# A change to a kernel

A Trainium2 kernel in Tile for eight cores. Each change is traced through the code before it is run; then its result is given, and at the end why.

## The inputs

From the reference program:

~~~python
D_MODEL = 1024
BATCH = 1
SEQ = 512
DEPTH = 1
GRID_W = 64
CTX_LEN = 256
HEAD_DIM = 64
A_HEADS = 4
A_KV_HEADS = 2
A_WIDTH = A_HEADS * HEAD_DIM
A_KV_WIDTH = A_KV_HEADS * HEAD_DIM
HY_WIDTH = 256
HY_ORDER = 2
HY_IN = (HY_ORDER + 1) * HY_WIDTH
HY_BANDS = 16
HY_EMB_DIM = 1 + 2 * HY_BANDS
HY_HIDDEN = 64
HY_FILTER_CH = 2 * HY_ORDER * HY_WIDTH
HY_FAST_DECAY = 0.3
HY_SLOW_DECAY = 1.5
HY_TARGET = 1e-2
D_HEADS = 4
D_VALUE_DIM = 2 * HEAD_DIM
D_WIDTH = D_HEADS * D_VALUE_DIM
D_QK_WIDTH = D_HEADS * 2 * HEAD_DIM
MIX_WIDTH = A_WIDTH + HY_WIDTH + D_WIDTH
IN_SPLITS = (A_WIDTH, A_WIDTH + A_KV_WIDTH, A_WIDTH + 2 * A_KV_WIDTH, A_WIDTH + 2 * A_KV_WIDTH + HY_IN, A_WIDTH + 2 * A_KV_WIDTH + HY_IN + D_QK_WIDTH, A_WIDTH + 2 * A_KV_WIDTH + HY_IN + 2 * D_QK_WIDTH)
IN_WIDTH = A_WIDTH + 2 * A_KV_WIDTH + HY_IN + 2 * D_QK_WIDTH + D_WIDTH
D_FF = 2816
ROPE_THETA = 10000.0
Q_BLOCK = 128
EPS = 1e-6
kernel_name = 'hybrid_parallel_heads_flow_block'
~~~

The reference program's inputs, by name, type and shape, before any split over the cores:

~~~text
x: bfloat16 [1, 512, 1024]
c: bfloat16 [1, 1024]
ctx: bfloat16 [1, 256, 1024]
c_ctx: bfloat16 [1024]
norm1_g: bfloat16 [1, 1024]
norm2_g: bfloat16 [1, 1024]
w_mod: bfloat16 [1, 1024, 6144]
b_mod: bfloat16 [1, 6144]
w_in: bfloat16 [1, 1024, 2816]
qn_a: bfloat16 [1, 64]
kn_a: bfloat16 [1, 64]
qn_d: bfloat16 [1, 64]
kn_d: bfloat16 [1, 64]
lam_q1: bfloat16 [1, 64]
lam_k1: bfloat16 [1, 64]
lam_q2: bfloat16 [1, 64]
lam_k2: bfloat16 [1, 64]
hy_conv_w: bfloat16 [1, 3, 768]
hy_conv_b: bfloat16 [1, 768]
hy_fw1: bfloat16 [1, 33, 64]
hy_fb1: bfloat16 [1, 64]
hy_fw2: bfloat16 [1, 64, 64]
hy_fb2: bfloat16 [1, 64]
hy_fw3: bfloat16 [1, 64, 1024]
hy_fb3: bfloat16 [1, 1024]
hy_freq: bfloat16 [1, 64]
hy_bias: bfloat16 [1, 2, 256]
g_out: bfloat16 [1, 1024]
w_out: bfloat16 [1, 1024, 1024]
w_up: bfloat16 [1, 1024, 5632]
ffn_conv_w: bfloat16 [1, 3, 2816]
ffn_conv_b: bfloat16 [1, 2816]
w_down: bfloat16 [1, 2816, 1024]
~~~

## The kernel

This version passes the check below. Parts that the changes do not touch are left out, as marked.

~~~python
import math
import ml_dtypes
import numpy as np
import concourse.bass as bass
from concourse import mybir
F32 = mybir.dt.float32
F32R = mybir.dt.float32r
BF16 = mybir.dt.bfloat16
ACT = mybir.ActivationFunctionType
ALU = mybir.AluOpType
AX = mybir.AxisListType
EPS = 1e-6
GROUPS = [list(range(8))]
ALL = ("core_a", "core_b", "hbm")
def input_shard_spec():
    return {
        "x": (None, ALL, None),
        "ctx": (None, ALL, None),
        "norm2_g": (None, ALL),
        "hy_bias": (None, None, ALL),
        "w_out": (None, None, ALL),
        "ffn_conv_w": (None, None, ALL),
        "ffn_conv_b": (None, ALL),
        "w_down": (None, ALL, None),
    }
def _tables():
# ... lines 27 to 38 left out
    dft = np.stack([np.cos(th), np.sin(th)], 1).astype(ml_dtypes.bfloat16)
# ... lines 40 to 47 left out
    ident = np.eye(128, dtype=np.float32)
    L = np.zeros((128, 128), np.float32)
# ... lines 50 to 61 left out
def kernel(tc, ins, outs):
# ... lines 63 to 75 left out
    V, S, G, T, Q = nc.vector, nc.scalar, nc.gpsimd, nc.tensor, nc.sync
# ... lines 77 to 82 left out
    ):
        REG = {}
        top = [0]
        def tl(name, shape, dt=F32, on=None, at=0):
            size = int(np.prod(shape[1:])) * (2 if dt == BF16 else 4)
            size = (size + 31) // 32 * 32
            if on is None:
                off = top[0]
                top[0] += size
                REG[name] = (off, size)
            else:
                off = REG[on][0] + at
                assert at + size <= REG[on][1], (name, on, at, size, REG[on])
                REG[name] = (off, size)
            return sb.tile(shape, dt, name=name, offset=off)
        def tmp(tag, shape, dt=F32, bufs=None):
            nb = {"f512": 4, "k0": 2, "sq": 2, "rk": 1, "jk": 1}.get(tag, bufs)
            return wk.tile(shape, dt, name=tag, tag=tag, **({"bufs": nb} if nb else {}))
        def psw(shape=(128, 1024), dt=F32):
            return pw.tile(list(shape), dt, name="w", tag="w")
        def psb(shape=(128, 512), dt=F32):
            return pb.tile(list(shape), dt, name="b", tag="b")
        def mm(o, l, r, st=True, sp=True):
            T.matmul(o, l, r, start=st, stop=sp)
        xt = tl("xt", [96, 1024], BF16)
        Q.dma_start(out=xt[0:64, :], in_=ins["x"][0])
        G.dma_start(out=xt[64:96, :], in_=ins["ctx"][0])
        v1 = tl("v1", [72, 128], BF16)
        S.dma_start(out=v1[0:8, :], in_=ins["c"][0].rearrange("(k p) -> k p", p=128))
        S.dma_start(out=v1[8:16, :], in_=ins["c_ctx"][:].rearrange("(k p) -> k p", p=128))
        ident_t = tl("ident_t", [128, 128], BF16)
        Q.dma_start(out=ident_t[:], in_=id_d[:, :])
        ident = ident_t[:]
        S.dma_start(out=v1[16:24, :], in_=ins["norm1_g"][0].rearrange("(k p) -> k p", p=128))
        S.dma_start(out=v1[24:72, :], in_=ins["b_mod"][0].rearrange("(k p) -> k p", p=128))
# ... lines 118 to 122 left out
        wi = tl("wi", [128, 8, 672], BF16)
        def lw(c0, n, off):
            Q.dma_start(out=wi[:, :, c0:c0 + n], in_=win[:, bass.ds(off, n)].rearrange("(k p) n -> p k n", p=128))
        v4 = tl("v4", [3, 64], BF16)
        G.dma_start(out=v4[0:1, :], in_=ins["hy_fb1"][:, :])
        G.dma_start(out=v4[1:2, :], in_=ins["hy_fb2"][:, :])
        G.dma_start(out=v4[2:3, :], in_=ins["hy_freq"][:, :])
        fw1b = tl("fw1b", [33, 64], BF16)
        G.dma_start(out=fw1b[:], in_=ins["hy_fw1"][0])
        zt = tl("zt", [128, 512], F32)
        G.dma_start(out=zt[0:33, :], in_=z_d[:, :])
        fw2b = tl("fw2b", [64, 64], BF16)
        G.dma_start(out=fw2b[:], in_=ins["hy_fw2"][0])
        v2 = tl("v2", [20, 128], BF16)
        G.dma_start(out=v2[0:1, :].rearrange("p (a n) -> p a n", a=2), in_=ins["kn_d"][:, :].unsqueeze(1).to_broadcast([1, 2, 64]))
        G.dma_start(out=v2[1:2, 0:64], in_=ins["qn_a"][:, :])
        G.dma_start(out=v2[1:2, 64:128], in_=ins["kn_a"][:, :])
        G.dma_start(out=v2[2:3, :].rearrange("p (a n) -> p a n", a=2), in_=ins["qn_d"][:, :].unsqueeze(1).to_broadcast([1, 2, 64]))
# ... lines 141 to 173 left out
        u0 = tl("u0", [96, 514])
        V.memset(u0[:, 0:1], 0.0)
        V.memset(u0[:, 513:514], 0.0)
        def vec_t(src, r, w, name):
            p = psb([128, 128], BF16)
            T.transpose(p[0:w, 0:r], src, ident[0:r, 0:r])
            o = tl(name, [w, r], F32)
            V.tensor_copy(o[:], p[0:w, 0:r])
            return o
# ... lines 183 to 212 left out
        EA = tl("EA", [128, 8, 6])
        XL = tl("XL", [128, 8, 512], BF16)
        XX = tl("XX", [128, 8, 256], BF16)
# ... lines 216 to 248 left out
        dft = tl("dft", [128, 4, 2, 512], BF16)
# ... lines 250 to 282 left out
        V.tensor_scalar(frq[:], v4T[:, 2:3], 1.0 / (2 * math.pi), None, op0=ALU.mult)
        def sine(dst, ps, bias):
            u = tmp("f512", [128, 512])
            u = u[0:64]
            V.tensor_scalar(u[:], ps, bias, frq[:], op0=ALU.add, op1=ALU.mult)
            n = tmp("f512", [128, 512])
            n = n[0:64]
            V.tensor_scalar(n[:], u[:], 12582912.0, None, op0=ALU.add)
            V.tensor_scalar(n[:], n[:], 12582912.0, None, op0=ALU.subtract)
            V.tensor_tensor(u[:], u[:], n[:], op=ALU.subtract)
            S.activation(dst, u[:], ACT.Sin, scale=6.2831850)
# ... lines 294 to 300 left out
        gcos, Lg = [], []
        def table(name, src):
            o = tl(name, [128, 512])
            ov = o[:].rearrange("p (r c) -> p r c", r=8)
            G.tensor_tensor(ov, src[:, 0:8].unsqueeze(2).to_broadcast([128, 8, 64]), src[:, 8:72].unsqueeze(1).to_broadcast([128, 8, 64]), op=ALU.add)
            return o
# ... lines 307 to 320 left out
        WH = tl("WH", [128, 8, 672], BF16)
        WL = tl("WL", [128, 8, 384], BF16)
        CH = tl("CH", [128, 8, 448], BF16)
        CL = tl("CL", [128, 8, 256], BF16)
# ... lines 325 to 339 left out
        def diag(j):
            G.tensor_tensor(rdg[:, j], identf[0:96, 0:96].unsqueeze(1).to_broadcast([96, 8, 96]), EA[0:96, :, 4 + j:5 + j].to_broadcast([96, 8, 96]), op=ALU.mult)
# ... lines 342 to 350 left out
        rb = tl("rb", [128, 768])
        b2T, qT, kT = tl("b2T", [128, 768], F32R), tl("qT", [128, 256], F32R), tl("kT", [128, 768], F32R)
        def proj(p, c0, n, lat, ctx, ks, last=None):
            for k in ks:
                mm(p[:, 0:n], WH[:, k, c0:c0 + 128], lat(k), k == 0, False)
                mm(p[:, 0:n], WL[:, k, c0 - 96:c0 + 32], lat(k), False, False)
                if ctx:
                    mm(p[:, 512:768], CH[:, k, c0 - 224:c0 - 96], ctx(k), k == 0, False)
                    mm(p[:, 512:768], CL[:, k, c0 - 224:c0 - 96], ctx(k), False, False)
            if last is not None:
                mm(p[:, 0:n], brow[:, c0:c0 + 128], last, False, True)
                if ctx:
                    mm(p[:, 512:768], brow[:, c0:c0 + 128], ri[:, 512:768], False, True)
        def unmix(dst, p, m, copy):
            pv = p[0:m].rearrange("p (b q) t -> p b q t", b=2)
            for d0, d1, t0, t1 in ((0, 512, 0, 64), (512, 768, 64, 96)):
                copy(dst[:, d0:d1].rearrange("p (b q t) -> p b q t", b=2, q=4), pv[:, :, :, t0:t1])
        def bias_rows(c0, n):
            p = psb()
            for k in range(8):
                mm(p[0:4, 0:n], sh4[:, k].rearrange("p v h -> p (v h)"), wi[:, k, c0:c0 + n], k == 0, k == 7)
            V.tensor_copy(brow[:, c0:c0 + n], p[0:4, 0:n])
        def evac(p, n):
            k0 = tmp("k0", [128, 768], F32R)
            V.tensor_copy(k0[:, 0:n], p[:, 0:n])
            sq = tmp("sq", [128, 768], F32R)
            S.activation(sq[:, 0:n], p[:, 0:n], ACT.Square)
            return k0, sq
        def norm_pe(j, k0, sq, n, nl, rel, rec):
            psx = psb()
            mm(psx[:, 0:nl], Lg[j][:], k0[:, 0:nl])
            pss = psw()
            mm(pss[:, 0:nl], bones[:], sq[:, 0:nl], True, False)
            mm(pss[:, 0:nl], onesr[0:4, :], rel, False, True)
            if n > nl:
                mm(pss[:, nl:n], bones[:], sq[:, nl:n], True, False)
                mm(pss[:, nl:n], onesr[0:4, :], rec, False, True)
            return psx, pss
        def norm_ew(j, k0, psx, pss, n, nl, gc, sn, dst):
            k0f = k0[:].bitcast(F32)
            rk = tmp("rk", [128, 768])
            S.activation(rk[:, 0:n], pss[:, 0:n], ACT.Ln, scale=1.0 / 64)
            S.activation(rk[:, 0:n], rk[:, 0:n], ACT.Exp, scale=-0.5)
            t1 = tmp("f512", [128, 512])
            sh = lambda a: a if nl == 512 else a.rearrange("p (t c) -> p t c", t=2)
            G.tensor_tensor(sh(t1[:, 0:nl]), sh(k0f[:, 0:nl]), gc, op=ALU.mult)
            t2 = tmp("f512", [128, 512])
            V.tensor_tensor(sh(t2[:, 0:nl]), sh(psx[:, 0:nl]), sn, op=ALU.mult)
            V.tensor_tensor(t2[:, 0:nl], t2[:, 0:nl], t1[:, 0:nl], op=ALU.add)
# ... lines 400 to 402 left out
        def unmix(dst, p, b, m, copy):
            for d0, t0, nt in ((0, 0, 64), (512, 64, 32)):
                copy(dst[:, d0 + 4 * nt * b:d0 + 4 * nt * (b + 1)].rearrange("p (q t) -> p q t", q=4), p[0:m, :, t0:t0 + nt])
        p0, p1 = psw(), psw()
        proj(p0, 352, 512, lat, ctx, range(0, 8))
        for b in range(2):
# ... lines 409 to 412 left out
        re = tl("re", [4, 768], F32R)
        S.activation(re[:], ri[:].bitcast(F32), ACT.Square, scale=math.sqrt(32 * EPS))
        proj(p1, 224, 512, lat, ctx, range(0, 2))
        proj(p0, 352, 512, lat, ctx, (), ri[:, 0:512])
        e0 = evac(p0, 768)
        for k in range(8):
            S.activation(WH[:, k, 480:672], wi[:, k, 480:672], ACT.Copy, scale=am[:, k, 0:1])
        proj(p1, 224, 512, lat, ctx, range(2, 4))
        p_mlp2 = psb()
# ... lines 422 to 428 left out
        S.preload_act_table_set("natural_log_exp_and_others")
        norm_ew(0, e0[0], *n0, 768, 512, gcos[0][:], sint[:], kT)
        e1 = evac(p1, 768)
        fw3f = tl("fw3f", [65, 128])
# ... lines 433 to 436 left out
        hf = tl("hf", [128, 4, 4, 32], on="xt")
        V.tensor_tensor(hf[:], pf[:].rearrange("p t (g c) -> p t g c", g=4), dec[:].unsqueeze(2).to_broadcast([128, 4, 4, 32]), op=ALU.mult)
        ha = tl("ha", [128, 512], F32R, on="wmA", at=0)
        S.activation(ha[:], hf[:].rearrange("p t g c -> p (t g c)"), ACT.Abs)
        bias_rows(0, 224)
        pq = psb()
        def own(ap):
            return ap.rearrange("p (t c) -> p t c", t=2)[:, :, bass.ds(half * 128, 128)]
        qlat = lambda k: XL[:].rearrange("p r (t k) -> p (r t) k", k=8).rearrange("p (t c) k -> p t c k", t=2)[:, :, bass.ds(half * 128, 128), k]
        proj(pq, 96, 256, qlat, None, range(0, 8), own(ri[:, 0:512]))
        n1 = norm_pe(1, *e1, 768, 512, re[:, 0:512], re[:, 512:768])
        e2 = evac(pq, 256)
        norm_ew(1, e1[0], *n1, 768, 512, gcos[1][:], sint[:], b2T)
        qaT = tl("qaT", [128, 256], F32R)
        V.tensor_copy(qaT[64:128, :].rearrange("p (t c) -> p t c", t=2), own(b2T[0:64, 0:512].bitcast(F32)))
        pn = psb()
        mm(pn[:], onesr[:], ha[:])
# ... lines 454 to 457 left out
        G.memset(hf[0:1, 0, 2:4, :], 0.0)
        hpm = tl("hpm", [128, 4, 2, 64], BF16, on="wmA", at=2048)
        hfv = hf[:].rearrange("p t (d o) c -> p t d (o c)", d=2)
        G.tensor_tensor(hpm[:, :, 0, :], hfv[:, :, 0, :], hfv[:, :, 1, :], op=ALU.add)
        G.tensor_tensor(hpm[:, :, 1, :], hfv[:, :, 0, :], hfv[:, :, 1, :], op=ALU.subtract)
        rotn = tl("rotn", [128, 2, 4, 64], on="h1")
        G.tensor_tensor(rotn[:], rot[:].unsqueeze(3).to_broadcast([128, 2, 4, 64]), hn[:].unsqueeze(1).unsqueeze(1).to_broadcast([128, 2, 4, 64]), op=ALU.mult)
        for b in range(2):
            pr = psb([128, 4, 96])
            mm(pr[:], onesr[0:96, :], rdg[:, 0, 4 * b:4 * b + 4, :].rearrange("p r t -> p (r t)"))
            unmix(rb, pr, b, 128, lambda o, i: S.activation(o, i, ACT.Copy))
        for k in range(8):
            S.activation(CH[:, k, 256:448], wi[:, k, 480:672], ACT.Copy, scale=am[:, k, 1:2])
        bias_rows(480, 192)
        wdn = tl("wdn", [128, 3, 1024], BF16, on="rdg")
        Q.dma_start(out=wdn[:, 0:2, :], in_=ins["w_down"][0, 0:256, :].rearrange("(k p) n -> p k n", p=128))
        Q.dma_start(out=wdn[0:96, 2, :], in_=ins["w_down"][0, 256:352, :])
        vt = tl("vt", [128, 6, 192], BF16)
        def vproj(i):
            p = psb()
            for k in range(8):
                mm(p[:, 0:192], xl[:, i * 128:(i + 1) * 128, k] if i < 4 else xx[:, i * 128 - 512:i * 128 - 384, k], WH[:, k, 480:672] if i < 4 else CH[:, k, 256:448], k == 0, False)
            mm(p[:, 0:192], ri[:, i * 128:(i + 1) * 128], brow[:, 480:672], False, True)
            S.activation(vt[:, i, :], p[:, 0:192], ACT.Copy, scale=r6[:, i:i + 1])
        vproj(0)
        n2 = norm_pe(2, *e2, 256, 256, own(re[:, 0:512]), None)
# ... lines 484 to 491 left out
        for a in range(2):
            p = psb([128, 4, 128])
            for f in range(4):
                for k in range(4):
                    mm(p[:, f, :], dft[:, k, a, f * 128:(f + 1) * 128], hpm[:, k, :, :].rearrange("p a b -> p (a b)"), k == 0, k == 3)
            kc.append(p)
        Kr = tl("Kr", [128, 4, 64])
        Ki = tl("Ki", [128, 4, 64])
        ka = tl("ka", [128, 4, 64], on="h2f", at=0)
        kb = tl("kb", [128, 4, 64], on="h2f", at=1024)
        V.tensor_tensor(Kr[:], kc[0][:, :, 0:64], rotn[:, 0], op=ALU.mult)
        V.tensor_tensor(Ki[:], kc[0][:, :, 64:128], rotn[:, 1], op=ALU.mult)
        V.tensor_tensor(ka[:], kc[1][:, :, 0:64], rotn[:, 1], op=ALU.mult)
        V.tensor_tensor(kb[:], kc[1][:, :, 64:128], rotn[:, 0], op=ALU.mult)
        G.tensor_tensor(Kr[:], Kr[:], ka[:], op=ALU.add)
        G.tensor_tensor(Kr[:], Kr[:], hb5[:].unsqueeze(1).to_broadcast([128, 4, 64]), op=ALU.add)
        G.tensor_tensor(Ki[:], Ki[:], kb[:], op=ALU.subtract)
        def scores(q, k):
            p = psw()
            mm(p[:, 0:512], q, k[:, 0:512])
            mm(p[:, 512:768], q, k[:, 512:768])
            ng = tmp("ng", [128, 1], bufs=4)
            V.tensor_reduce(ng[:], p[:, 0:768], axis=AX.X, op=ALU.max, negate=True)
            pr = tmp("pr", [128, 768], BF16)
            rsum = tmp("rsum", [128, 1], bufs=4)
            S.activation(pr[:], p[:, 0:768], ACT.Exp, bias=ng[:], accum_out=rsum[:])
            return pr, rsum
        def probs_t(pr):
            pt = psb([128, 6, 128], BF16)
            for i in range(6):
                T.transpose(pt[:, i, :], pr[:, i * 128:(i + 1) * 128], ident)
            ptb = tmp("ptb", [128, 6, 128], BF16)
            V.tensor_copy(ptb[:, 0:3], pt[:, 0:3])
            S.activation(ptb[:, 3:6], pt[:, 3:6], ACT.Copy)
            return ptb
        def values(ptb, rsum, vcols, nv):
            po = psb()
            for i in range(6):
                mm(po[:, 0:nv], ptb[:, i, :], vt[:, i, vcols:vcols + nv], i == 0, i == 5)
            rc = tmp("rc", [128, 1], bufs=4)
            V.reciprocal(rc[:], rsum[:])
            return po, rc
        yd = tl("yd", [128, 2, 128], BF16)
        ya = tl("ya", [128, 2, 64], BF16)
# ... lines 536 to 539 left out
        def out_a(t, po, rc):
            oa = tmp("oa", [128, 64])
            V.tensor_scalar(oa[:], po[:, 0:64], rc[:], None, op0=ALU.mult)
            jk = tmp("jka", [128, 64])
            S.activation(jk[:], oa[:], ACT.Square, accum_out=sx[:, t:t + 1])
            G.tensor_copy(ya[:, t, :], oa[:])
        def out_d0(po0, rc0):
            od = tmp("od", [128, 128])
            V.tensor_scalar(od[:], po0[:, 0:128], rc0[:], None, op0=ALU.mult)
            return od
        def out_d1(t, od, po1, rc1):
            c1 = tmp("c1", [128, 1])
            V.tensor_tensor(c1[:], rc1[:], nlam[:], op=ALU.mult)
            V.scalar_tensor_tensor(od[:], po1[:, 0:128], c1[:], od[:], op0=ALU.mult, op1=ALU.add)
            jk = tmp("jkd", [128, 128])
            S.activation(jk[:], od[:], ACT.Square, accum_out=ssd[:, t:t + 1])
            rd = tmp("rd", [128, 1])
            S.activation(rd[:], ssd[:, t:t + 1], ACT.Ln, scale=1.0 / 128, bias=epst[:])
            S.activation(rd[:], rd[:], ACT.Exp, scale=-0.5)
            return lambda: V.tensor_scalar(yd[:, t, :], od[:], rd[:], None, op0=ALU.mult)
        def conv_in(o, src):
            p = psb([128, 2, 4, 32])
            for a in range(2):
                for f in range(4):
                    for k in range(4):
                        mm(p[:, a, f, :], dft[:, k, a, f * 128:(f + 1) * 128], src[:, k, :], k == 0, k == 3)
            k0, k1 = o * 32, (o + 1) * 32
            y1 = tmp("y1", [128, 2, 4, 32])
            V.tensor_tensor(y1[:], p[:], Kr[:, :, k0:k1].unsqueeze(1).to_broadcast([128, 2, 4, 32]), op=ALU.mult)
            y2 = tmp("y2", [128, 2, 4, 32])
            V.tensor_tensor(y2[:], p[:], Ki[:, :, k0:k1].unsqueeze(1).to_broadcast([128, 2, 4, 32]), op=ALU.mult)
            y = tmp("yy", [128, 2, 4, 32], BF16)
            V.tensor_tensor(y[:, 0], y1[:, 0], y2[:, 1], op=ALU.add)
            V.tensor_tensor(y[:, 1], y1[:, 1], y2[:, 0], op=ALU.subtract)
            return y
        def conv_out(y, gate, dst):
            q = psb([128, 4, 32])
            for t in range(4):
                for a in range(2):
                    for f in range(4):
                        mm(q[:, t, :], dft[:, f, a, t * 128:(t + 1) * 128], y[:, a, f, :], a == 0 and f == 0, a == 1 and f == 3)
            V.tensor_tensor(dst, q[:], gate, op=ALU.mult)
        tq = lambda t: slice(t * 128, (t + 1) * 128)
        unit_a = lambda t: scores(qaT[64:128, tq(t)], b2T[64:128, :])
        unit_d = lambda t, c: scores(qT[64 * c:64 * c + 64, tq(t)], kT[64 * c:64 * c + 64, :])
        a0 = unit_a(0)
        v3T = vec_t(v3[:], 8, 96, "v3T")
        ph = psb()
        for k in range(8):
            mm(ph[0:96, :], WH[:, k, 0:96], lat(k), k == 0, False)
        mm(ph[0:96, :], brow[:, 0:96], ri[:, 0:512], False, True)
        a1 = unit_a(1)
        V.tensor_tensor(u0[:, 1:513], ph[0:96, :], rb[0:96, 0:512], op=ALU.mult)
        u1 = tl("u1", [96, 512], on="zt")
        S.activation(u1[:], u0[:, 1:513], ACT.Identity, scale=v3T[:, 1:2], bias=v3T[:, 3:4])
        ta0 = probs_t(a0[0])
        d00 = unit_d(0, 0)
        V.scalar_tensor_tensor(u1[:], u0[:, 0:512], v3T[:, 0:1], u1[:], op0=ALU.mult, op1=ALU.add)
        ub = tl("ub", [96, 512], BF16, on="wmA", at=3072)
        V.scalar_tensor_tensor(ub[:], u0[:, 2:514], v3T[:, 2:3], u1[:], op0=ALU.mult, op1=ALU.add)
        pa0 = values(ta0, a0[1], 0, 64)
        ta1 = probs_t(a1[0])
# ... lines 602 to 604 left out
        for i in range(4):
            T.transpose(put[:, i, :], ub[:, i * 128:(i + 1) * 128], ident[0:96, 0:96])
        ut = tl("ut", [128, 4, 96], BF16)
        V.tensor_copy(ut[:], put[:])
# ... lines 609 to 624 left out
        pd0 = values(td0, d00[1], 64, 128)
        v2T = vec_t(v2[:], 20, 128, "v2T")
        v5T = vec_t(v5[:], 8, 128, "v5T")
        V.tensor_scalar(v2T[:, 16:20], v2T[:, 16:20], 0.8, None, op0=ALU.mult)
        G.tensor_tensor(woD[:], woD[:], v2T[:, 16:20].unsqueeze(2).to_broadcast([128, 4, 128]), op=ALU.mult)
        for h in range(2):
            G.tensor_tensor(woX[:, h], woX[:, h], v5T[:].unsqueeze(2).to_broadcast([128, 8, 128]), op=ALU.mult)
        wsum = tl("wsum", [128, 3])
        V.tensor_tensor(wsum[:, 0:2], v2T[:, 4:6], v2T[:, 6:8], op=ALU.add)
        V.tensor_tensor(wsum[:, 0:2], wsum[:, 0:2], v2T[:, 8:10], op=ALU.add)
        V.tensor_tensor(wsum[0:96, 2:3], v3T[:, 4:5], v3T[:, 5:6], op=ALU.add)
        V.tensor_tensor(wsum[0:96, 2:3], wsum[0:96, 2:3], v3T[:, 6:7], op=ALU.add)
        pB = psb([128, 4, 2])
        for j in range(4):
# ... lines 639 to 655 left out
        EX = tl("EX", [128, 8, 7])
        EYX = tl("EYX", [128, 8, 256], BF16, on="wi", at=0)
        EYD = [tl("EYD%d" % t, [128, 8, 128], BF16, on="wi", at=4096 + 2048 * t) for t in range(2)]
        ES = [tl("ES%d" % t, [128, 8, 2]) for t in range(2)]
        EH = [tl("EH%d" % t, [128, 8, 256], BF16, on="WH", at=4096 * t) for t in range(2)]
        ED = [tl("ED0", [128, 8, 256], BF16, on="wmB", at=0), tl("ED1", [128, 8, 257], BF16, on="dft", at=0)]
        EO = [tl("EO0", [128, 2, 8, 128], BF16, on="XX", at=0), tl("EO1", [128, 2, 8, 128], BF16, on="wmB", at=4096)]
        EL = tl("EL", [1, 8, 128], BF16)
# ... lines 664 to 666 left out
        for t in range(2):
            T.transpose(pY[0:64, t * 128:(t + 1) * 128], ya[:, t, :], ident)
        for i in range(4):
            r0 = 64 + 32 * (i % 2)
            c0 = 128 * (i // 2)
            T.transpose(pY[r0:r0 + 32, c0:c0 + 128], yhb[:, i, :], ident, tile_position=(0, r0))
        S.activation(yX[:], pY[:], ACT.Copy)
        with tc.collective(replica_groups=GROUPS, shared_outs=[EX[:], EYX[:], EL[:]] + [e[:] for p in (EYD, ES, EH, ED, EO) for e in p], sems=13) as cc:
            sems = list(cc.sems)
            def gather(dst, src, pat="R p f -> S p R f", how="repeat"):
                s = sems.pop()
                inc = cc.remote_dma_broadcast_einops(dst, src, remote_sem=s, **{how: pat})
                cc.wait_inc(s, inc, acquire=[dst])
            def turn_d(t):
                p = psb([128, 128], BF16)
                T.transpose(p[:], yd[:, t, :], ident)
                return p
            def send_d(t, p):
                V.tensor_copy(yD[:, t * 128:(t + 1) * 128], p[:])
                gather(EYD[t][:], yD[:, t * 128:(t + 1) * 128])
            gather(EX[:], sx[:])
            gather(EYX[:], yX[:])
            r8 = tl("r8", [128, 2, 4])
            YX = [tl("YX%d" % t, [128, 8, 128], BF16, on="CH", at=3072 + 2048 * t) for t in range(2)]
            def scales():
                V.tensor_reduce(r8[:, :, 0:2], EX[:, :, 0:2].rearrange("p (a h) j -> p j h a", h=2), axis=AX.X, op=ALU.add)
                V.tensor_reduce(r8[:, :, 2:4], EX[:, :, 2:6].rearrange("p r (j g) -> p j g r", j=2), axis=AX.X, op=ALU.add)
                S.activation(r8[:], r8[:], ACT.Ln, scale=1.0 / 256, bias=epst[:])
                S.activation(r8[:], r8[:], ACT.Exp, scale=-0.5)
            def diag8(t, eng):
                d8 = tl("d8%d" % t, [128, 4, 128], BF16, on="CH", at=1024 * t)
                eng.tensor_tensor(d8[:], ident.unsqueeze(1).to_broadcast([128, 4, 128]), r8[:, t, :].unsqueeze(2).to_broadcast([128, 4, 128]), op=ALU.mult)
                return d8
            def rows8(t, d8):
                p = psb()
                for h in range(2):
                    o = p[:, h * 128:(h + 1) * 128]
                    mm(o, masks[:, 0, :], d8[:, h, :], True, False)
                    mm(o, masks[:, 1, :], d8[:, 2, :], False, False)
                    mm(o, masks[:, 2, :], d8[:, 3, :], False, True)
                MB = tl("MB%d" % t, [128, 256], BF16, on="CH", at=2048 + 512 * t)
                S.activation(MB[:], p[:, 0:256], ACT.Copy)
                return MB
            def scaled(t, MB, aa=range(4)):
                EYv = EYX[:].rearrange("p (a h) (t f) -> p a h t f", h=2, t=2)[:, :, :, t, :]
                Yv = YX[t][:].rearrange("p (a h) f -> p a h f", h=2)
                for a in aa:
                    V.tensor_tensor(Yv[:, a], EYv[:, a], MB[:].rearrange("p (h f) -> p h f", h=2), op=ALU.mult)
            a2 = tl("a2", [128, 1])
            g2d = tl("g2d", [128, 128], BF16)
            identr = tl("identr", [128, 128], F32R)
            x1T = tl("x1T", [128, 512], F32R, on="CL", at=0)
            sq2 = tl("sq2", [128, 512], F32R, on="CL", at=2048)
            xg = tl("xg", [128, 512], BF16, on="WL", at=0)
            r2 = tl("r2", [128, 2, 2])
            d4 = tl("d4", [128, 4, 128], F32R, on="wmA", at=0)
            r2b = tl("r2b", [128, 512], on="wi", at=8192)
            def mix(t):
                px = psw([128, 2, 512])
                for r in range(8):
                    for g in range(2):
                        mm(px[:, g, 0:128], woX[:, g, r, :], YX[t][:, r, :], r == 0, False)
                for g in range(2):
                    for d in range(4):
                        mm(px[:, g, 0:128], woD[:, d, :], EYD[t][:, 2 * d + g, :], False, d == 3)
                return px
            def stream(t, px):
                c = slice(256 * t, 256 * t + 256)
                V.scalar_tensor_tensor(x1T[:, c].rearrange("p (g r q) -> p g r q", g=2, r=2), px[:, :, 0:128].rearrange("p g (r q) -> p g r q", r=2), mB[:, 0:1], xl[:, c, bass.ds(pid, 1)].rearrange("p (g r q) o -> p g r (q o)", g=2, r=2), op0=ALU.mult, op1=ALU.add)
                x1f = x1T[:, c].bitcast(F32)
                V.tensor_scalar(xg[:, c], x1f, a2[:], None, op0=ALU.mult)
                S.activation(sq2[:, c], x1f, ACT.Square)
                gather(EH[t][:], xg[:, c])
            def squares(t):
                p2 = psb([128, 2, 2])
                for i in range(2):
                    mm(p2[:, i, :], sq2[:, 256 * t + i * 128:256 * t + (i + 1) * 128], onesr[:, 0:2])
                s2t = tmp("s2t", [128, 2])
                V.tensor_copy(s2t[:], p2[:, :, 0])
                gather(ES[t][:], s2t[:])
            def token_scale(t):
                V.tensor_reduce(r2[:, t, :], ES[t][:].rearrange("p r j -> p j r"), axis=AX.X, op=ALU.add)
                S.activation(r2[:, t, :], r2[:, t, :], ACT.Ln, scale=1.0 / 1024, bias=epst[:])
                S.activation(r2[:, t, :], r2[:, t, :], ACT.Exp, scale=-0.5)
                for i in range(2):
                    V.tensor_scalar(d4[:, 2 * t + i, :], identf, r2[:, t, i:i + 1], None, op0=ALU.mult)
            def token_rows(t):
                p = psb()
                for i in range(2):
                    mm(p[:, i * 128:(i + 1) * 128], onesr[:], d4[:, 2 * t + i, :])
                S.activation(r2b[:, 256 * t:256 * t + 256], p[:, 0:256], ACT.Copy)
            blk = [(0, 128), (128, 128), (256, 96)]
            wcol = {0: (v2T, 4, 6, 8, 10), 1: (v2T, 5, 7, 9, 11), 2: (v3T, 4, 5, 6, 7)}
            act = tl("act", [128, 3, 512], BF16, on="WL", at=2048)
            As = [tl("As%d" % b, [128, 514], on=o) for b, o in enumerate(("b2T", "kT", "rb"))]
            Vs = [tl("Vs%d" % b, [128, 512], on=o) for b, o in enumerate(("sint", "gcos0", "gcos1"))]
            sv = tl("sv", [128, 6])
            cb = tl("cb", [128, 3])
            dn = [tl("dn0", [128, 8, 256], BF16, on="wi", at=0), tl("dn1", [128, 8, 257], BF16, on="wi", at=4096)]
            fb = tl("fb", [128, 4, 128], BF16, on="h1")
            fl = tl("fl", [1, 128], BF16)
            def shifts_pe():
                sh = tl("shb", [128, 8, 2], BF16)
                V.tensor_copy(sh[:, :, 0], EX[:, :, 6])
                V.tensor_tensor(sh[:, :, 1], EX[:, :, 6], sh[:, :, 0], op=ALU.subtract)
                p = psb([128, 6, 2])
                for b, (c0, n) in enumerate(blk):
                    for j in range(2):
                        for k in range(8):
                            mm(p[0:n, 2 * b + j, :], wup[:, k, 352 * j + c0:352 * j + c0 + n], sh[:, k, :], k == 0, k == 7)
                return p
            def shifts_ew(p):
                V.tensor_reduce(sv[:, 0:4], p[:, 0:4, :], axis=AX.X, op=ALU.add)
                V.tensor_reduce(sv[0:96, 4:6], p[0:96, 4:6, :], axis=AX.X, op=ALU.add)
                V.tensor_tensor(cb[:, 0:2], wsum[:, 0:2], sv[:, 0:4:2], op=ALU.mult)
                V.tensor_tensor(cb[:, 0:2], cb[:, 0:2], v2T[:, 10:12], op=ALU.add)
                V.scalar_tensor_tensor(cb[0:96, 2:3], wsum[0:96, 2:3], sv[0:96, 4:5], v3T[:, 7:8], op0=ALU.mult, op1=ALU.add)
                for b, (c0, n) in enumerate(blk):
                    S.activation(As[b][0:n, 0:514:513], sv[0:n, 2 * b:2 * b + 1].to_broadcast([n, 2]), ACT.Copy, scale=-1.0)
            def up(t, b):
                c0, n = blk[b]
                p = psb()
                for j in range(2):
                    for k in range(8):
                        mm(p[0:n, 256 * j:256 * j + 256], wup[:, k, 352 * j + c0:352 * j + c0 + n], EH[t][:, k, :], k == 0, k == 7)
                return p
            def glu(t, b, p, before=None):
                c0, n = blk[b]
                src, w0, w1, w2, bc = wcol[b]
                rs = r2b[0:n, 256 * t:256 * t + 256]
                u0, u1 = (0, 255) if t == 0 else (255, 512)
                m = u1 - u0
                V.tensor_tensor(As[b][0:n, 1 + 256 * t:257 + 256 * t], p[0:n, 0:256], rs, op=ALU.mult)
                a = tmp("f512", [128, 512])
                S.activation(a[0:n, 0:m], As[b][0:n, u0 + 1:u1 + 1], ACT.Identity, scale=src[0:n, w1:w1 + 1], bias=cb[0:n, b:b + 1])
                V.tensor_tensor(Vs[b][0:n, 256 * t:256 * t + 256], p[0:n, 256:512], rs, op=ALU.mult)
                if before:
                    before()
                V.scalar_tensor_tensor(a[0:n, 0:m], As[b][0:n, u0:u1], src[0:n, w0:w0 + 1], a[0:n, 0:m], op0=ALU.mult, op1=ALU.add)
                V.scalar_tensor_tensor(a[0:n, 0:m], As[b][0:n, u0 + 2:u1 + 2], src[0:n, w2:w2 + 1], a[0:n, 0:m], op0=ALU.mult, op1=ALU.add)
                ge = tmp("f512", [128, 512])
                S.activation(ge[0:n, 0:m], a[0:n, 0:m], ACT.Gelu_apprx_tanh)
                return lambda: V.scalar_tensor_tensor(act[0:n, b, u0:u1], Vs[b][0:n, u0:u1], sv[0:n, 2 * b + 1:2 * b + 2], ge[0:n, 0:m], op0=ALU.add, op1=ALU.mult)
            def down_first():
                for s in range(4):
                    p = psw([128, 2, 512])
                    for j in range(2):
                        for b, (c0, n) in enumerate(blk):
                            f0 = (2 * s + j) * 128
                            mm(p[:, j, 0:255], wdn[0:n, b, f0:f0 + 128], act[0:n, b, 0:255], b == 0, b == 2)
                    S.activation(dn[0][:, 2 * s:2 * s + 2, 0:255], p[:, :, 0:255], ACT.Copy)
                gather(ED[0][:], dn[0][:], "R p S f -> S p R f", "rearrange")
            def down(t):
                u0, u1 = (0, 255) if t == 0 else (255, 512)
                m = u1 - u0
                ps = []
                for s in range(2):
                    w = psw([128, 2, 512])
                    ps += [w[:, 0, 0:m], w[:, 1, 0:m]]
                for s in range(4):
                    ps.append(psb()[:, 0:m])
                def part(s, b):
                    c0, n = blk[b]
                    mm(ps[s], wdn[0:n, b, s * 128:(s + 1) * 128], act[0:n, b, u0:u1], b == 0, b == 2)
                for b in range(2):
                    for s in range(8):
                        part(s, b)
                for s in range(8):
                    part(s, 2)
                    if s % 2:
                        V.tensor_copy(dn[t][:, s, 0:m], ps[s])
                    else:
                        S.activation(dn[t][:, s, 0:m], ps[s], ACT.Copy)
                gather(ED[t][:], dn[t][:], "R p S f -> S p R f", "rearrange")
            def total(t):
                p = psb([128, 2, 128])
                for i in range(2):
                    u = 255 * t + 128 * i
                    mm(p[:, i, :], x1T[:, u:u + 128], identr[:], True, False)
                    for r in range(8):
                        mm(p[:, i, :], ED[t][:, r, 128 * i:128 * i + 128], g2d[:], False, r == 7)
                V.tensor_copy(fb[:, 2 * t:2 * t + 2, :], p[:])
                gather(EO[t][:], fb[:, 2 * t:2 * t + 2, :], "R p t f -> S p t R f")
                if t:
                    q = psb([128, 128])
                    mm(q[0:1, :], x1T[:, 511:512], identr[:], True, False)
                    for r in range(8):
                        mm(q[0:1, :], ED[1][:, r, 256:257], g2d[:], False, r == 7)
                    S.activation(fl[:], q[0:1, :], ACT.Copy)
                    gather(EL[:], fl[:])
            def spin(n):
                p = psb()
                for i in range(n):
                    mm(p[:], wup[:, i % 8, 0:128], wup[:, i % 8, 128:640])
            yd0 = out_d1(0, od0, *pd1)
            td0 = probs_t(d10[0])
            yd0()
            send_d(0, turn_d(0))
            scales()
            pd0 = values(td0, d10[1], 64, 128)
            d80 = diag8(0, V)
            d81 = diag8(1, G)
            td1 = probs_t(d11[0])
            MB0 = rows8(0, d80)
            od1 = out_d0(*pd0)
            pd1 = values(td1, d11[1], 64, 128)
            MB1 = rows8(1, d81)
            shp = shifts_pe()
            yd1 = out_d1(1, od1, *pd1)
            scaled(0, MB0)
            yd1()
            pt1 = turn_d(1)
            scaled(1, MB1, range(2))
            send_d(1, pt1)
            scaled(1, MB1, range(2, 4))
            V.scalar_tensor_tensor(a2[:], mB[:, 2:3], 1.0, v2T[:, 3:4], op0=ALU.add, op1=ALU.mult)
            px0 = mix(0)
            stream(0, px0)
            px1 = mix(1)
            squares(0)
            stream(1, px1)
            squares(1)
            shifts_ew(shp)
            V.tensor_copy(identr[:], identf)
            V.tensor_scalar(g2d[:], identf, mB[:, 3:4], None, op0=ALU.mult)
            V.memset(dn[0][:, :, 255:256], 0.0)
            us = [up(0, 0)]
            token_scale(0)
            token_rows(0)
            token_scale(1)
            S.preload_act_table_set("gelu_apprx_tanh_and_others")
            us.append(up(0, 1))
            fin = glu(0, 0, us[0])
            us.append(up(0, 2))
            token_rows(1)
            fin = glu(0, 1, us[1], fin)
            us.append(up(1, 0))
            fin = glu(0, 2, us[2], fin)
            us.append(up(1, 1))
            fin = glu(1, 0, us[3], fin)
            us.append(up(1, 2))
            fin = glu(1, 1, us[4], fin)
            down_first()
            fin = glu(1, 2, us[5], fin)
            fin()
            down(1)
            total(0)
            out = outs[0][0]
            Q.dma_start(out=out[0:128, :], in_=EO[0][:, 0].rearrange("p r f -> p (r f)"))
            S.dma_start(out=out[128:255, :], in_=EO[0][0:127, 1].rearrange("p r f -> p (r f)"))
            total(1)
            Q.dma_start(out=out[255:511, :].rearrange("(t p) n -> p t n", p=128), in_=EO[1][:].rearrange("p t r f -> p t (r f)"))
            S.dma_start(out=out[511:512, :], in_=EL[:].rearrange("p r f -> p (r f)"))
~~~

## The check

Each version is built for the chip and then run in the instruction-level simulator with its race detector on. The run must end, and the outputs must be finite and agree with the reference within bounds. A version can fail by a data race, a semaphore race, a deadlock, NaN or inf, wrong values, a read of memory that it has not written, or a refusal by the build. The simulator fills memory that was never written with NaN and refuses most reads of bytes that still belong to an earlier tile. Tile gives a tile its slot at its first write; tiles of one tag take their slots in the order in which the code first writes them, while other ready work may be reordered; a deadlock over slots is found when the kernel is built. The race detector takes semaphore waits and drains, with what follows from them, as order. Queue order serves between TensorE's matmuls and transposes, except in the row-tile case below; on another engine it does not order a compute instruction's write after an earlier compute instruction's read, whatever the distance. It also counts as data races, when nothing orders them, two engines on one PSUM bank and 32-partition quadrant, reads included; two matmuls from different row tiles of one tiling mode into one bank and quadrant; and two Pool instructions in which different Q7 cores both read or both write the same 16 partitions, the cores being counted from each operand's start partition. A wait on an engine's compute instruction covers its earlier compute instructions. Most reads of SBUF or PSUM bytes last written under another tensor's name are refused, padding included.

## Change 1, to the kernel above

~~~diff
--- before.py
+++ after.py
@@ -721,11 +721,13 @@
             r2 = tl("r2", [128, 2, 2])
             d4 = tl("d4", [128, 4, 128], F32R, on="wmA", at=0)
             r2b = tl("r2b", [128, 512], on="wi", at=8192)
-            def mix(t):
+            def mix(t, between=None):
                 px = psw([128, 2, 512])
                 for r in range(8):
                     for g in range(2):
                         mm(px[:, g, 0:128], woX[:, g, r, :], YX[t][:, r, :], r == 0, False)
+                if between:
+                    between()
                 for g in range(2):
                     for d in range(4):
                         mm(px[:, g, 0:128], woD[:, d, :], EYD[t][:, 2 * d + g, :], False, d == 3)
@@ -748,6 +750,7 @@
                 V.tensor_reduce(r2[:, t, :], ES[t][:].rearrange("p r j -> p j r"), axis=AX.X, op=ALU.add)
                 S.activation(r2[:, t, :], r2[:, t, :], ACT.Ln, scale=1.0 / 1024, bias=epst[:])
                 S.activation(r2[:, t, :], r2[:, t, :], ACT.Exp, scale=-0.5)
+            def token_diag(t):
                 for i in range(2):
                     V.tensor_scalar(d4[:, 2 * t + i, :], identf, r2[:, t, i:i + 1], None, op0=ALU.mult)
             def token_rows(t):
@@ -758,7 +761,9 @@
             blk = [(0, 128), (128, 128), (256, 96)]
             wcol = {0: (v2T, 4, 6, 8, 10), 1: (v2T, 5, 7, 9, 11), 2: (v3T, 4, 5, 6, 7)}
             act = tl("act", [128, 3, 512], BF16, on="WL", at=2048)
-            As = [tl("As%d" % b, [128, 514], on=o) for b, o in enumerate(("b2T", "kT", "rb"))]
+            As = [tl("As%d" % b, [128, 257], on=o) for b, o in enumerate(("b2T", "kT", "rb"))]
+            Ab = [tl("Ab%d" % b, [128, 260], BF16, on=o, at=1088) for b, o in enumerate(("b2T", "kT", "rb"))]
+            taps = tl("taps", [128, 3, 3, 128], BF16, on="dft", at=4128)
             Vs = [tl("Vs%d" % b, [128, 512], on=o) for b, o in enumerate(("sint", "gcos0", "gcos1"))]
             sv = tl("sv", [128, 6])
             cb = tl("cb", [128, 3])
@@ -782,7 +787,8 @@
                 V.tensor_tensor(cb[:, 0:2], cb[:, 0:2], v2T[:, 10:12], op=ALU.add)
                 V.scalar_tensor_tensor(cb[0:96, 2:3], wsum[0:96, 2:3], sv[0:96, 4:5], v3T[:, 7:8], op0=ALU.mult, op1=ALU.add)
                 for b, (c0, n) in enumerate(blk):
-                    S.activation(As[b][0:n, 0:514:513], sv[0:n, 2 * b:2 * b + 1].to_broadcast([n, 2]), ACT.Copy, scale=-1.0)
+                    S.activation(As[b][0:n, 0:1], sv[0:n, 2 * b:2 * b + 1], ACT.Copy, scale=-1.0)
+                    S.activation(Ab[b][0:n, 258:259], sv[0:n, 2 * b:2 * b + 1], ACT.Copy, scale=-1.0)
             def up(t, b):
                 c0, n = blk[b]
                 p = psb()
@@ -790,23 +796,38 @@
                     for k in range(8):
                         mm(p[0:n, 256 * j:256 * j + 256], wup[:, k, 352 * j + c0:352 * j + c0 + n], EH[t][:, k, :], k == 0, k == 7)
                 return p
-            def glu(t, b, p, before=None):
+            def glu(b, p, before=None):
                 c0, n = blk[b]
                 src, w0, w1, w2, bc = wcol[b]
-                rs = r2b[0:n, 256 * t:256 * t + 256]
-                u0, u1 = (0, 255) if t == 0 else (255, 512)
-                m = u1 - u0
-                V.tensor_tensor(As[b][0:n, 1 + 256 * t:257 + 256 * t], p[0:n, 0:256], rs, op=ALU.mult)
+                rs = r2b[0:n, 0:256]
+                V.tensor_tensor(As[b][0:n, 1:257], p[0:n, 0:256], rs, op=ALU.mult)
                 a = tmp("f512", [128, 512])
-                S.activation(a[0:n, 0:m], As[b][0:n, u0 + 1:u1 + 1], ACT.Identity, scale=src[0:n, w1:w1 + 1], bias=cb[0:n, b:b + 1])
-                V.tensor_tensor(Vs[b][0:n, 256 * t:256 * t + 256], p[0:n, 256:512], rs, op=ALU.mult)
+                S.activation(a[0:n, 0:255], As[b][0:n, 1:256], ACT.Identity, scale=src[0:n, w1:w1 + 1], bias=cb[0:n, b:b + 1])
+                G.tensor_copy(Ab[b][0:n, 0:2], As[b][0:n, 255:257])
+                V.tensor_tensor(Vs[b][0:n, 0:256], p[0:n, 256:512], rs, op=ALU.mult)
                 if before:
                     before()
-                V.scalar_tensor_tensor(a[0:n, 0:m], As[b][0:n, u0:u1], src[0:n, w0:w0 + 1], a[0:n, 0:m], op0=ALU.mult, op1=ALU.add)
-                V.scalar_tensor_tensor(a[0:n, 0:m], As[b][0:n, u0 + 2:u1 + 2], src[0:n, w2:w2 + 1], a[0:n, 0:m], op0=ALU.mult, op1=ALU.add)
+                V.scalar_tensor_tensor(a[0:n, 0:255], As[b][0:n, 0:255], src[0:n, w0:w0 + 1], a[0:n, 0:255], op0=ALU.mult, op1=ALU.add)
+                V.scalar_tensor_tensor(a[0:n, 0:255], As[b][0:n, 2:257], src[0:n, w2:w2 + 1], a[0:n, 0:255], op0=ALU.mult, op1=ALU.add)
                 ge = tmp("f512", [128, 512])
-                S.activation(ge[0:n, 0:m], a[0:n, 0:m], ACT.Gelu_apprx_tanh)
-                return lambda: V.scalar_tensor_tensor(act[0:n, b, u0:u1], Vs[b][0:n, u0:u1], sv[0:n, 2 * b + 1:2 * b + 2], ge[0:n, 0:m], op0=ALU.add, op1=ALU.mult)
+                S.activation(ge[0:n, 0:255], a[0:n, 0:255], ACT.Gelu_apprx_tanh)
+                return lambda: gate(b, 0, 255, ge)
+            def gate(b, u0, u1, ge):
+                n = blk[b][1]
+                V.scalar_tensor_tensor(act[0:n, b, u0:u1], Vs[b][0:n, u0:u1], sv[0:n, 2 * b + 1:2 * b + 2], ge[0:n, 0:u1 - u0], op0=ALU.add, op1=ALU.mult)
+            def scale1(b, p):
+                c0, n = blk[b]
+                rs = r2b[0:n, 256:512]
+                V.tensor_tensor(Ab[b][0:n, 2:258], p[0:n, 0:256], rs, op=ALU.mult)
+                V.tensor_tensor(Vs[b][0:n, 256:512], p[0:n, 256:512], rs, op=ALU.mult)
+            def conv1(b):
+                n = blk[b][1]
+                p = psb()
+                for j in range(3):
+                    mm(p[0:n, 0:257], taps[0:n, b, j, 0:n], Ab[b][0:n, j:j + 257], j == 0, j == 2)
+                ge = tmp("f512", [128, 512])
+                S.activation(ge[0:n, 0:257], p[0:n, 0:257], ACT.Gelu_apprx_tanh, bias=cb[0:n, b:b + 1])
+                gate(b, 255, 512, ge)
             def down_first():
                 for s in range(4):
                     p = psw([128, 2, 512])
@@ -816,28 +837,28 @@
                             mm(p[:, j, 0:255], wdn[0:n, b, f0:f0 + 128], act[0:n, b, 0:255], b == 0, b == 2)
                     S.activation(dn[0][:, 2 * s:2 * s + 2, 0:255], p[:, :, 0:255], ACT.Copy)
                 gather(ED[0][:], dn[0][:], "R p S f -> S p R f", "rearrange")
-            def down(t):
-                u0, u1 = (0, 255) if t == 0 else (255, 512)
-                m = u1 - u0
-                ps = []
-                for s in range(2):
-                    w = psw([128, 2, 512])
-                    ps += [w[:, 0, 0:m], w[:, 1, 0:m]]
-                for s in range(4):
-                    ps.append(psb()[:, 0:m])
+            def down_last():
+                ws = [psw([128, 2, 512]) for s in range(2)]
+                ps = [w[:, j, 0:257] for w in ws for j in range(2)] + [psb()[:, 0:257] for s in range(4)]
                 def part(s, b):
                     c0, n = blk[b]
-                    mm(ps[s], wdn[0:n, b, s * 128:(s + 1) * 128], act[0:n, b, u0:u1], b == 0, b == 2)
+                    mm(ps[s], wdn[0:n, b, s * 128:(s + 1) * 128], act[0:n, b, 255:512], b == 0, b == 2)
                 for b in range(2):
                     for s in range(8):
                         part(s, b)
                 for s in range(8):
                     part(s, 2)
-                    if s % 2:
-                        V.tensor_copy(dn[t][:, s, 0:m], ps[s])
+                    if s in (1, 3):
+                        o, i = dn[1][:, s - 1:s + 1, :], ws[s // 2][:, :, 0:257]
+                    elif s < 4:
+                        continue
                     else:
-                        S.activation(dn[t][:, s, 0:m], ps[s], ACT.Copy)
-                gather(ED[t][:], dn[t][:], "R p S f -> S p R f", "rearrange")
+                        o, i = dn[1][:, s, :], ps[s]
+                    if s in (1, 4, 6):
+                        S.activation(o, i, ACT.Copy)
+                    else:
+                        V.tensor_copy(o, i)
+                gather(ED[1][:], dn[1][:], "R p S f -> S p R f", "rearrange")
             def total(t):
                 p = psb([128, 2, 128])
                 for i in range(2):
@@ -871,45 +892,50 @@
             od1 = out_d0(*pd0)
             pd1 = values(td1, d11[1], 64, 128)
             MB1 = rows8(1, d81)
-            shp = shifts_pe()
             yd1 = out_d1(1, od1, *pd1)
             scaled(0, MB0)
-            yd1()
-            pt1 = turn_d(1)
-            scaled(1, MB1, range(2))
-            send_d(1, pt1)
-            scaled(1, MB1, range(2, 4))
             V.scalar_tensor_tensor(a2[:], mB[:, 2:3], 1.0, v2T[:, 3:4], op0=ALU.add, op1=ALU.mult)
-            px0 = mix(0)
-            stream(0, px0)
-            px1 = mix(1)
-            squares(0)
-            stream(1, px1)
-            squares(1)
-            shifts_ew(shp)
             V.tensor_copy(identr[:], identf)
             V.tensor_scalar(g2d[:], identf, mB[:, 3:4], None, op0=ALU.mult)
+            yd1()
+            scaled(1, MB1)
             V.memset(dn[0][:, :, 255:256], 0.0)
+            px0 = mix(0)
+            pt1 = turn_d(1)
+            send_d(1, pt1)
+            stream(0, px0)
+            px1 = mix(1, lambda: squares(0))
+            stream(1, px1)
+            shp = shifts_pe()
+            shifts_ew(shp)
+            squares(1)
+            for b, (src, c) in enumerate(((v2T, slice(4, 10, 2)), (v2T, slice(5, 11, 2)), (v3T, slice(4, 7)))):
+                n = blk[b][1]
+                G.tensor_tensor(taps[0:n, b], ident[0:n].unsqueeze(1).to_broadcast([n, 3, 128]), src[0:n, c].unsqueeze(2).to_broadcast([n, 3, 128]), op=ALU.mult)
             us = [up(0, 0)]
             token_scale(0)
+            token_diag(0)
             token_rows(0)
             token_scale(1)
             S.preload_act_table_set("gelu_apprx_tanh_and_others")
             us.append(up(0, 1))
-            fin = glu(0, 0, us[0])
+            fin = glu(0, us[0], lambda: token_diag(1))
+            token_rows(1)
             us.append(up(0, 2))
-            token_rows(1)
-            fin = glu(0, 1, us[1], fin)
+            fin = glu(1, us[1], fin)
             us.append(up(1, 0))
-            fin = glu(0, 2, us[2], fin)
+            fin = glu(2, us[2], fin)
+            scale1(0, us[3])
+            fin()
             us.append(up(1, 1))
-            fin = glu(1, 0, us[3], fin)
+            conv1(0)
+            scale1(1, us[4])
             us.append(up(1, 2))
-            fin = glu(1, 1, us[4], fin)
+            conv1(1)
+            scale1(2, us[5])
             down_first()
-            fin = glu(1, 2, us[5], fin)
-            fin()
-            down(1)
+            conv1(2)
+            down_last()
             total(0)
             out = outs[0][0]
             Q.dma_start(out=out[0:128, :], in_=EO[0][:, 0].rearrange("p r f -> p (r f)"))
~~~

### Trace

1. The hunks in order.
   - `mix`: a `between` hook between the woX and woD matmuls of `px` (tag "w").
   - `token_scale` is split; `token_diag` writes `d4`.
   - `As` shrinks to 257 columns; new `Ab` (bf16, offset 1088 of b2T/kT/rb) and `taps` (dft, offset 4128).
   - `shifts_ew`: two pad writes per block.
   - `glu` serves the first half only; new `gate`, `scale1`, `conv1` (tags "b", "f512").
   - `down_last`: paired evacuations of `ws` into `dn[1]`.
   - The schedule: `shifts_pe`, `turn_d(1)`, the `dn[0]` memset, `identr` and `g2d` move; a `taps` loop is added on Pool.

2. Offsets. `As` is 257·4 = 1028 bytes, padded to 1056. `Ab` starts at 1088 and takes 260·2 = 520, padded to 544, ending at 1632, within the 3072 bytes of b2T, kT and rb. `taps` is 3·3·128·2 = 2304 bytes, 4128 to 6432, within dft's 4·2·512·2 = 8192. ED1 lies on dft at 0 with 8·257·2 = 4112, padded to 4128. The peers' writes end at byte 4112, so `taps` begins clear of them. Every new tile uses `on`, so the total does not grow.

3. Who held those bytes? The last printed dft reads are the matmuls of `conv_in` and `conv_out`, which precede the collective; ED1, already placed on dft, needs them finished too. b2T and kT are last read by `unit_a` and `unit_d` scores, whose results feed `d11` and earlier, all ahead of `shifts_ew`. rb's last printed use is the `u0` product; later uses, if any, are in left-out lines ahead of the collective.

4. Is each byte of `As` and `Ab` written before it is read? `As` column 0 comes from `As[b][0:n, 0:1]` in `shifts_ew`, columns 1 to 256 from `V.tensor_tensor(As[b][0:n, 1:257]...`. Reads are 1:256, 0:255, 2:257 and, in the `G.tensor_copy`, 255:257. `Ab`: 0:2 from `G.tensor_copy`, 2:258 from `scale1`, 258 from `shifts_ew`. `conv1` reads `j:j + 257`: 0..256, 1..257, 2..258. Column 259 is never read. Covered, under the right name.

5. Are the convolution indices right? `As` column 1+t holds token t, so 255:257 are tokens 254 and 255, landing in `Ab` 0 and 1. Tokens 256..511 are `Ab` 2..257. Output i is token 255+i and needs tokens 254+i, 255+i, 256+i: columns i, i+1, i+2. At i=0: 254, 255, 256. At i=100: 354, 355, 356. At i=256: 510, 511 and the pad -sv. For taps, `slice(4, 10, 2)` gives 4, 6, 8, `slice(5, 11, 2)` gives 5, 7, 9, and v3T 4, 5, 6, equal to `wcol`'s w0, w1, w2. `taps[0:n, b, j, 0:n]` is diagonal, so lhsT.T @ rhs scales each row by its own tap. `cb` enters as the Gelu's bias, as it did through Identity. Values are now rounded to bf16 before the convolution, while sums stay fp32 in PSUM; `xg`, `act` and the weights are already bf16.

6. Legality. The tap matmuls are bf16 with K=M=n (128, 128, 96) and 257 fp32 columns, inside one 2 KiB bank, with `start` only at j=0. Odd bf16 starts (j=1) are legal: the Trainium skill asks only for an element-size start. Pool operands (`Ab`, `As`, `taps`, `ident`, v2T, v3T) are all in SBUF, starting at partition 0, so each Q7 core stays on its own 16 partitions. `ident[0:n].unsqueeze(1).to_broadcast` is the form of `diag8`.

7. Does the earlier `V.memset(dn[0][:, :, 255:256], 0.0)` damage EYX? dn0 is wi 0..4096, exactly EYX. EYX's readers are `scaled(0)` and `scaled(1, MB1)`, now over all four `a`, and both stand before the memset. EYD0 begins at 4096, out of reach of dn0, so `mix` is unharmed. The later writes of dn0 cover 0:255, so column 255 stays zero.

8. dn1 spans wi 4096 to 8208, while r2b starts at 8192: 16 bytes overlap. Can `down_last` write before r2b is finished? The last r2b read is in `scale1(2, us[5])`; dn1's first write comes after it, so the slot waits for r2b's release. No r2b access follows dn1.

9. Slots of tag "b". `down_last` holds four at once together with two "w", and 4·1 + 2·2 banks fill eight, so four slots and two pairs are taken. Sequence: up00, rows0, up01, rows1, up02, up10, up11, conv0, up12, conv1, conv2, then four. up00 is read in `glu(0)`, which precedes up02. up01 is read in `glu(1)`, ahead of up11. rows1 is read by the r2b copy, ahead of conv0. up02 is read in `glu(2)`, ahead of up12. up10 is read in `scale1(0)`, ahead of conv1(1). The last four need conv outputs consumed by Gelu. Every release stands earlier in code, so no cycle forms. "f512": a0, ge0, a1, ge1 fill four; a2 takes a0, whose last read is ge0's Gelu. `fin` runs for ge0 in `glu(1)`, ge1 in `glu(2)`, ge2 explicitly.

10. PSUM sharing. `squares(0)` runs inside the open `px1` group but writes a "b" tile, another bank, so its start flag cannot clear px1's bits. In `down_last`, `ws[0]` is read at s=1, after both its groups end, and `ws[1]` at s=3; banks of 4..7 are separate. All eight rows of dn1 are written: 0–1, 2–3, 4, 5, 6, 7.

11. Cross-core order. `mix(0)` now precedes `send_d(1)`, but needs only EX, EYX and EYD0, which every core has sent before. `squares(0)` needs sq2 from `stream(0)`, ahead of it. The gathers remain 13 for `sems=13`, in the same order: EYD1, EH0, ES0, EH1, ES1, ED0, ED1. EH, ES and ED keep their buffers.

12. Other moved reads. `token_rows(1)` follows `glu(0, us[0], lambda: token_diag(1))`, so d4 rows 2 and 3 are written first. `down_first` reads act 0:255 after all three `fin` runs; `down_last` reads 255:512 after `conv1(2)`. `gate(b, 255, 512, ge)` reads Vs column 255, written by `glu`. `gate` as a function does not disturb `conv_out`, whose parameter shadows it. `identr` and `g2d` read identf and mB, and mB serves `a2` before them.

13. Nothing found stands. The riskiest new access is the Pool and matmul use of `Ab` and `taps` over retired tiles, closed by the offsets 1088..1632 and 4128 and by full column coverage. The residual risk is bf16 tolerance and left-out lines. A pass is forecast.

Verdict before the run: it passes the check (chance of passing: 83 in 100).

### Result

The version passed the check.

## Why change 1 passed

A near version deadlocked:

~~~text
concourse.bass_interp.DeadlockException: Deadlock detected!
Tile dn0_1235 (needed by I-1334, InstMemset from kernel.py::900) is waiting for a slot of tag 'offset=6656 bytes=4096 bufs=1 align_bytes=32' of pool 'sb' (bufs=1); all of that tag's slots are held by EYX_1182.
If the tiles on a line above must be live at the same time, raise bufs= for their tag or give some of them another tag.
If tiles on the same bytes must be live at the same time, give one of them other bytes, for example with offset= or a larger ring window.
Core 0, ins I-1335, InstTensorScalarPtr from kernel.py::559 deadlocked waiting for instruction I-1334, InstMemset from kernel.py::900 to start in instruction I-1335
[cut]
~~~

From that version to this one:

~~~diff
--- before.py
+++ after.py
@@ -898,7 +898,7 @@
             V.tensor_copy(identr[:], identf)
             V.tensor_scalar(g2d[:], identf, mB[:, 3:4], None, op0=ALU.mult)
-            V.memset(dn[0][:, :, 255:256], 0.0)
             yd1()
             scaled(1, MB1)
+            V.memset(dn[0][:, :, 255:256], 0.0)
             px0 = mix(0)
             pt1 = turn_d(1)
~~~

The place most likely to break is the early `V.memset(dn[0][:, :, 255:256], 0.0)`. `dn0` and `EYX` both stand `on="wi", at=0`, and both take 8·256·2 = 4096 bytes. The memset is the first write of `dn0`, so it needs the bytes of `EYX`, which are free only after the last read of `EYX`. Those reads are the `V.tensor_tensor` instructions of `scaled(0, MB0)` and `scaled(1, MB1)`, on VectorE.

In this version the memset follows `scaled(1, MB1)`, so all its releasers are earlier in the same queue. In the near version it stood ahead of `yd1()` and `scaled(1, MB1)`. The message says `dn0_1235`, needed by the memset I-1334, waits for a slot held by `EYX_1182`, and that I-1335, an InstTensorScalarPtr, waits for I-1334 to start. Line 559, counted from the left-out marks, is the `V.tensor_scalar` in the lambda that `out_d1` returns, so I-1335 is that of `yd1`. The reads of `scaled(1, MB1)` stand behind both, so the slot could never be freed.

The rule comes from the check's text and the message: Tile gives a slot at the first write, and a cycle over slots is found at build. The Trainium skill adds that VectorE's queue is strict FIFO. In the kernel before the change, the memset came after both `scaled(1, MB1, ...)` calls, which protected it.

On a chip. No chip run of this version is shown, and a pass in the simulator leaves that open.

The trace in hindsight. The forecast was right. Step 7 decided it: "both stand before the memset". It asks whether the memset would "damage EYX", while the near run shows that the wrong place gives a slot deadlock at build.

Step 9 is false in "The last four need conv outputs consumed by Gelu". By its own sequence and four slots, the four tiles before the last four are conv0, up12, conv1 and conv2. That is three conv outputs, and one `up` tile read in `scale1(2, us[5])`; all are read before `down_last`. Its slot counts hold although the pool lines are left out: the four "b" tiles and two "w" pairs that are live at once fill all eight PSUM banks, and `tmp` prints four for "f512".

The pass settles the bf16 tolerance that step 13 left open, and the reuse of `dft`, whose last readers `conv_in` and `conv_out` are called only in left-out lines that step 3 could not see.

To carry over. When a first write to a tile placed over another tile's bytes is moved earlier, and the engine issues its instructions in the order written, as under `tc.manual_schedule()`, check that every read of the old tile on the same engine stands ahead of it in that order; otherwise the slot is never freed.
